# A change to a kernel

A Trainium2 kernel in raw Bass. Each change is traced through the code before it is run; then its result is given, and at the end why.

## The inputs

From the reference program:

~~~python
D_MODEL = 1024
BATCH = 1
SEQ = 256
DEPTH = 1
N_MEM = 256
HEAD_DIM = 64
N_GMLP_GROUPS = 6
N_FOX_HEADS = 6
N_MEM_HEADS = 4
D_GMLP = N_GMLP_GROUPS * HEAD_DIM
D_FOX = N_FOX_HEADS * HEAD_DIM
D_MEMQ = N_MEM_HEADS * HEAD_DIM
D_MIX = D_GMLP + D_FOX + D_MEMQ
D_IN = 2 * D_GMLP + 3 * D_FOX + N_FOX_HEADS + D_MEMQ
CHUNK = 128
Q_BLOCK = 128
D_FF = 4 * D_MODEL
RMS_EPS = 1e-6
NEG_INF = -1e30
DEPTH_2 = 2
N_MIXERS = 2
A_HEADS = 16
A_KV_HEADS = 2
A_HEAD_DIM = 64
WINDOW = 128
BLOCK = 128
NUM_BUCKETS = 32
MAX_DISTANCE = 128
B_HEADS = 16
Q_LORA = 256
KV_LORA = 128
QK_NOPE = 64
QK_ROPE = 32
V_DIM = 64
ROPE_BASE = 10000.0
D_FF_2 = 2816
EPS = 1e-6
NEG = -1e30
N_A_LAYERS = (DEPTH_2 + 1) // 2
N_B_LAYERS = DEPTH_2 // 2
A_IN_COLS = (A_HEADS + 2 * A_KV_HEADS) * A_HEAD_DIM
B_IN_COLS = Q_LORA + KV_LORA + QK_ROPE
_drawn_inputs = setup_inputs
def setup_inputs(seed=0):
    out = dict(first_inputs(seed))
    for name, value in second_inputs(seed + 1).items():
        if name != "x":
            out[name + "_2"] = value
    return out
def setup_inputs(seed=0):
    import zlib
    import numpy as np
    out = dict(_drawn_inputs(seed))
    spreads = {}
    factors = {'norm_mem': 8.0,
     'gmlp_v_norm': 3.056,
     'ffn_norm1_2': 3.314,
     'mix_norm_2': 3.024,
     'ffn_norm2_2': 3.421,
     'a_q_gain_2': 8.0,
     'a_k_gain_2': 8.0,
     'a_sinks_2': 4.31,
     'b_q_norm_2': 8.0,
     'b_kv_norm_2': 5.047,
     'b_q_gain_2': 8.0,
     'b_k_gain_2': 8.0}
    for name, (base, spread) in spreads.items():
        noise = np.random.default_rng([zlib.crc32(name.encode()), seed]).standard_normal(out[name].shape)
        drawn = base * np.exp(spread * noise) if base else spread * noise
        out[name] = __import__('jax').numpy.asarray(drawn.astype(out[name].dtype))
    for name, factor in factors.items():
        out[name] = (out[name] * factor).astype(out[name].dtype)
    return out
~~~

## The kernel

This version passes the check below. Parts that the changes do not touch are left out, as marked.

~~~python
import math
from contextlib import ExitStack
import concourse.bass as bass
from concourse import mybir
F32 = mybir.dt.float32
F32R = mybir.dt.float32r
I32 = mybir.dt.int32
ALU = mybir.AluOpType
ACT = mybir.ActivationFunctionType
AX = mybir.AxisListType
P = 128
TT = 2
TOK = TT * P
D = 1024
KD = D // P
# ... lines 16 to 22 left out
def build(nc, i, out):
    blocks = []
    first = {}
# ... lines 26 to 52 left out
        first[stage] = len(blocks)
# ... lines 54 to 69 left out
    if "MB" in STAGES:
        first["b_in"] = len(blocks)
# ... lines 72 to 83 left out
    with ExitStack() as ctx:
# ... lines 85 to 92 left out
        h_hi = sb("h_hi", [P, KD, TOK], F32R)
        h_lo = sb("h_lo", [P, KD, TOK], F32R)
# ... lines 95 to 98 left out
        act_hi = sb("act_hi", [P, 3, 512], F32R)
        act_lo = sb("act_lo", [P, 3, 512], F32R)
# ... lines 101 to 105 left out
        ident = sb("ident", [P, P])
# ... lines 107 to 113 left out
        ps = ctx.enter_context(nc.psum_tensor("ps", [P, 8, 512], F32))
        landed = [sem(f"landed{s}") for s in range(RAW)]
        hi_ready = sem("hi_ready")
        lo_ready = sem("lo_ready")
        block_used = sem("block_used")
# ... lines 119 to 134 left out
        norm_rstd = sem("norm_rstd")
# ... lines 136 to 159 left out
        def parts(b):
            return view(w_hi, b % RING, shape(b)), view(w_lo, b % RING, shape(b))
        def load(b, source=None, turn=0):
            if b >= RAW:
                nc.sync.wait_ge(lo_ready, b - RAW + 1 + RAW * turn)
# ... lines 165 to 171 left out
        def round_block(b, turn=0):
            if b >= NB:
                return
            if b >= RING:
                nc.scalar.wait_ge(block_used, b - RING + 1 + RAW * turn)
            nc.scalar.wait_ge(landed[b % RAW], 16 * (b // RAW + 1) + 16 * turn)
            n = size(b)
            nc.scalar.copy(w_hi[:, b % RING, 0:n], raw[:, b % RAW, 0:n]).then_inc(hi_ready, 1)
        def split_block(b, turn=0):
            if b >= NB:
                return
            nc.vector.wait_ge(hi_ready, b + 1 + RAW * turn)
            n = size(b)
            nc.vector.tensor_tensor(w_lo[:, b % RING, 0:n], raw[:, b % RAW, 0:n],
                                    w_hi[:, b % RING, 0:n].bitcast(F32), ALU.subtract).then_inc(lo_ready, 1)
        QUARTERS = 4
        def split_quarter(b, quarter):
# ... lines 189 to 191 left out
            cols = slice(quarter * n, (quarter + 1) * n)
            last = nc.vector.tensor_tensor(w_lo[:, b % RING, cols], raw[:, b % RAW, cols],
                                           w_hi[:, b % RING, cols].bitcast(F32), ALU.subtract)
            if quarter == QUARTERS - 1:
                last.then_inc(lo_ready, 1)
        def product(to, still, moving, start, stop):
            nc.tensor.matmul(to, still[0], moving[0], start=start, stop=False, skip_group_check=True)
            nc.tensor.matmul(to, still[0], moving[1], start=False, stop=False, skip_group_check=True)
            return nc.tensor.matmul(to, still[1], moving[0], start=False, stop=stop, skip_group_check=True)
        def features_out(b, to, kn=KD, turn=0, wait_h=None):
            nc.tensor.wait_ge(lo_ready, b + 1 + RAW * turn)
            hi, lo = parts(b)
            k_n, cols = shape(b)
            for f in range(cols // P):
                for k in range(k_n):
                    if wait_h is not None and f == 0 and k % 2 == 0:
                        nc.tensor.wait_ge(h_lo_ready, wait_h + k // 2 + 1)
# ... lines 209 to 217 stand in the diff
                if before and t == order[1]:
                    before()
                for c in range(0, cols, 512):
                    w = min(512, cols - c)
                    for k in range(k_n):
                        if wait_h is not None and t == order[0] and c == 0 and k % 2 == 0:
# ... lines 224 to 230 stand in the diff
            last.then_inc(block_used, 1)
        def y_bank(r, t):
            return (6, 0)[t] if STAGES[r][0] == "M" else 4 + 2 * t
        def turn_bank(n):
            return 2 if n in (2, 5, 8) else 0
        squares = {"h": 0, "y": 0}
        def junk_free():
            if squares["h"]:
                nc.scalar.wait_ge(sumsq_ready, squares["h"])
            if squares["y"]:
                nc.scalar.wait_ge(y_sumsq, squares["y"])
# ... lines 242 to 250 left out
        def rsqrt_pool(to, sums_of, count, done, eps=EPS, negate=False):
            n = sums_of.shape[1]
            pool_then(nc.gpsimd.tensor_scalar(to, sums_of, 1.0 / count, eps, ALU.mult, ALU.add))
            last = nc.gpsimd.tensor_tensor(to, to, halves[:, 0:n], ALU.pow)
            if negate:
                pool_then(last)
                last = nc.gpsimd.tensor_scalar(to, to, -1.0, None, ALU.mult)
            last.then_inc(done, 1)
        def norm_pool(n):
            for t in range(TT):
                c = 2 * n + t
                nc.gpsimd.wait_ge(sumsq_ready, c + 1)
                rsqrt_pool(rstd[:, c:c + 1], sums[:, c:c + 1], D, norm_rstd)
# ... lines 264 to 268 left out
        def norm_vector_diag(n):
            for t in range(TT):
                c = 2 * n + t
                nc.vector.wait_ge(norm_rstd, c + 1)
# ... lines 273 to 277 left out
                nc.vector.tensor_scalar(diag[:, t, :], ident[:, :], rstd[:, c:c + 1], None, ALU.mult).then_inc(diag_ready, 1)
        def norm_tensor_turn(n, source):
            for t in range(TT):
                nc.tensor.wait_ge(diag_ready, 2 * n + t + 1)
                for k in range(KD):
                    col = (k % 2) * TOK + t * P
                    last = nc.tensor.matmul(ps[:, k // 2, col:col + P], source[:, t, k * P:(k + 1) * P], diag[:, t, :],
# ... lines 285 to 289 left out
        def plain_tensor_turn(n):
            for t in range(TT):
                for half in range(2):
                    nc.tensor.wait_ge(x_ready, x_halves(n - 2, t, half))
                    for k in range(4 * half, 4 * half + 4):
                        col = (k % 2) * TOK + t * P
                        last = nc.tensor.transpose(ps[:, turn_bank(n) + k // 2, col:col + P], x[:, t, k * P:(k + 1) * P], ident[:, :])
# ... lines 297 to 300 left out
        FEED = {2: 0, 3: 1, 5: 2, 6: 3, 8: 4}
# ... lines 302 to 306 left out
        row_of_both = row[:, :].unsqueeze(1).to_broadcast([P, 2, TOK])
        def row_vector_diag(n):
            for t in range(TT):
                nc.vector.wait_ge(norm_rstd, 2 * n + t + 1)
                nc.vector.tensor_scalar(y_scale[:, t:t + 1], token_scale(n, t), 0.5, None, ALU.mult)
                last = nc.vector.tensor_scalar(diag[:, t, :], ident[:, :], token_scale(n, t), None, ALU.mult)
            last.then_inc(row_diag_ready, 1)
        def row_tensor(n):
            nc.tensor.wait_ge(row_diag_ready, FEED[n] + 1)
# ... lines 316 to 318 left out
        def row_vector_copy(n):
            nc.vector.wait_ge(row_psum, FEED[n] + 1)
            nc.vector.tensor_copy(row[:, :], ps[:, 3, 0:TOK]).then_inc(row_ready, 1)
            nc.vector.wait_ge(row_ready, FEED[n] + 1)
        def times_row(to, bank):
            return nc.vector.tensor_tensor(to.rearrange("p (f t) -> p f t", f=2), ps[:, bank, :].rearrange("p (f t) -> p f t", f=2),
# ... lines 325 to 327 left out
        def norm_scalar_round(n):
            for j in range(4):
                nc.scalar.wait_ge(h_psum, 4 * n + j + 1)
                for half in range(2):
                    k = 2 * j + half
                    last = nc.scalar.activation(h_hi[:, k, :], ps[:, turn_bank(n) + j, half * TOK:(half + 1) * TOK], ACT.Copy, scale=norm_gain(n, k))
                last.then_inc(h_hi_ready, 1)
        def norm_vector_split(n):
            for j in range(4):
                nc.vector.wait_ge(h_hi_ready, 4 * n + j + 1)
                for half in range(2):
                    k = 2 * j + half
                    last = nc.vector.scalar_tensor_tensor(h_lo[:, k, :], ps[:, turn_bank(n) + j, half * TOK:(half + 1) * TOK], norm_gain(n, k),
                                                          h_hi[:, k, :].bitcast(F32), ALU.mult, ALU.subtract)
# ... lines 342 to 346 left out
        def y_wait(engine, r, t):
            if t == 0:
                engine.wait_ge(y_tile, 2 * r + 1)
            else:
                engine.wait_ge(block_used, y_block(r) + 1)
        def add_scaled(r, scale):
            for t in range(TT):
                for half in range(2):
# ... lines 355 to 358 left out
                    cols = slice(512 * half, 512 * half + 512)
                    nc.vector.scalar_tensor_tensor(x[:, t, cols], ps[:, y_bank(r, t) + half, :], y_scale[:, t:t + 1] if scale is None else scale,
                                                   x[:, t, cols], ALU.mult, ALU.add).then_inc(x_ready, 1)
# ... lines 362 to 368 left out
        def add_normed_vector(r, m):
            nc.vector.wait_ge(post_gain_landed, 16 * (m + 1))
            for t in range(TT):
# ... lines 372 to 376 left out
                for half in range(2):
                    cols = slice(512 * half, 512 * half + 512)
                    nc.vector.scalar_tensor_tensor(x[:, t, cols], xn[:, t, cols], rstd[:, c:c + 1], x[:, t, cols],
# ... lines 380 to 429 left out
        def turn_tensor(pair):
# ... lines 431 to 433 left out
            for h in pair:
                nc.tensor.wait_ge(prob_ready, h.e + 1)
                for s in range(TT):
                    for t in range(s if h.causal else 0, TT):
                        col = s * TOK + t * P - (s * P if h.causal else 0)
                        last = nc.tensor.transpose(ps[:, 2 + h.e % 2, col:col + P], h.weights(t)[:, s * P:(s + 1) * P], ident[:, :])
# ... lines 440 to 468 left out
        def out_rows(r, b, tile, t, begin, end):
            nc.tensor.wait_ge(lo_ready, b + 1)
            hi, lo = parts(b)
            still = h_hi[:, tile, t * P:(t + 1) * P], h_lo[:, tile, t * P:(t + 1) * P]
            for half in range(2):
                cols = slice(half * 512, (half + 1) * 512)
                last = product(ps[:, y_bank(r, t) + half, :], still, (hi[:, tile % 2, cols], lo[:, tile % 2, cols]), begin, end)
# ... lines 476 to 487 left out
        def turned_scalar(h):
# ... lines 489 to 493 left out
            nc.scalar.copy(prob_t[:, e % 2, 0:n], ps[:, 2 + e % 2, 0:n]).then_inc(turned_ready, 1)
        def out_scalar(h):
            nc.scalar.wait_ge(o_psum, h.e + 1)
            nc.scalar.copy(h_hi[:, h.tile, :], ps[:, 4 + h.e // 2 % 2, 0:TOK]).then_inc(o_hi_ready, 1)
# ... lines 498 to 532 left out
        def out_vector(h):
            pair = h.e // 2
            nc.vector.wait_ge(o_hi_ready, pair + 1)
            nc.vector.tensor_tensor(h_lo[:, h.tile, :], ps[:, 4 + pair % 2, 0:TOK], h_hi[:, h.tile, :].bitcast(F32),
                                    ALU.subtract).then_inc(o_lo_ready, 1)
# ... lines 538 to 595 left out
        PROJ_TO = [km, vm, uv[:, :, 0:256], uv[:, :, 256:512], uv[:, :, 512:768], fqk[:, 0:2, :], fqk[:, 2:4, :],
# ... lines 597 to 615 left out
        table_hi, table_lo = act_lo[:, 0, 0:P], act_lo[:, 0, P:2 * P]
# ... lines 617 to 619 left out
        hot = [act_hi[:, :, :].rearrange("p a b -> p (a b)")[:, 0:PAIRS],
               act_lo[:, :, :].rearrange("p a b -> p (a b)")[:, 2 * P:2 * P + PAIRS]]
# ... lines 622 to 639 left out
        def dist_pool(c):
# ... lines 641 to 644 left out
            query = window[:, 127 + 8 * c:135 + 8 * c].unsqueeze(2).to_broadcast([P, 8, P])
            nc.gpsimd.tensor_tensor(dist.rearrange("p (j u) -> p j u", j=8), query, key, ALU.subtract).then_inc(dist_ready, 1)
# ... lines 647 to 652 left out
        def bias_tensor(c):
# ... lines 654 to 656 left out
            for half in range(2):
                to, marks = ps[:, 2 * (c % 2) + half, :], hot[c % 2][:, half * 512:(half + 1) * 512]
                nc.tensor.matmul(to, table_hi, marks, start=True, stop=False, skip_group_check=True)
                last = nc.tensor.matmul(to, table_lo, marks, start=False, stop=True, skip_group_check=True)
            last.then_inc(bias_psum, 1)
        def bias_scalar(c):
# ... lines 663 to 665 left out
            nc.scalar.copy(staged[c % 2][0:64, :], ps[0:64, 2 * (c % 2):2 * (c % 2) + 2, :].rearrange("p b c -> p (b c)")).then_inc(bias_out, 1)
# ... lines 667 to 703 left out
        def head_a(h):
            r = (h % 2) * HD
            g = h // 8
            return Head(E_A + h, lambda t: qt_a[r:r + HD, h // 2, t * P:(t + 1) * P], lambda n: kt_a[r:r + HD, g, 0:n],
                        lambda s: kva[:, s, P + g * HD:P + (g + 1) * HD],
                        lambda t: bias[:, h % BR, t * P:3 * P if t else P], lambda t: -1.0, h // 2, r, prob_causal, sink=sinks[:, h:h + 1],
                        wait_tensor=lambda: nc.tensor.wait_ge(a_turned_out, 2 + h // 4), minus_sink=minus_sinks[:, h:h + 1],
                        wait_vector=lambda: nc.vector.wait_ge(bias_landed[h % BR], 32 * (h // BR + 1)))
        heads_a = [head_a(h) for h in range(AH)]
        BH, QK = 16, 96
        qb = carve(0, TT, BH * QK)
# ... lines 715 to 720 stand in the diff
        kc = scratch[:, :].rearrange("p (t h d) -> p t h d", t=TT, h=BH)
        ss_q, ss_k, minus_rs_q, rs_k = (small[:, 32 * n:32 * n + 32] for n in range(4))
        q_sq = [arena[:, 8704:10240], arena[:, 7168:8704]]
        EARLY = 10
        EARLY_KEYS = 8
        def q_at(t, h):
            return t * EARLY + h if h < EARLY else TT * EARLY + t * (BH - EARLY) + h - EARLY
        ss_c, rs_c = sums[:, 48:54], rstd[:, 48:52]
        cos, sin = (keep[:, 32 * n:32 * n + 32].rearrange("p (t c) -> p t c", t=TT) for n in range(2))
        gq, gk = keep[:, 64:160], keep[:, 160:256]
        qb_col, kb_col = keep[0:QK, 512:513], keep[0:QK, 513:514]
        rot = {name: keep[:, 256 + 32 * n:288 + 32 * n].rearrange("p (t c) -> p t c", t=TT)
# ... lines 733 to 743 left out
        c_squares = sem("c_squares")
        c_rstd = sem("c_rstd")
        cn_ready = sem("cn_ready")
        c_turned = sem("c_turned")
        c_hi = sem("c_hi")
        c_lo = sem("c_lo")
        up_half = sem("up_half")
        up_scalar = sem("up_scalar")
        up_vector = sem("up_vector")
# ... lines 753 to 772 left out
        def turn_qk_tensor(h):
# ... lines 774 to 781 left out
            for t in range(TT):
                nc.tensor.transpose(ps[0:QK, 6 + h % 2, t * P:(t + 1) * P], qb[:, t, h * QK:(h + 1) * QK], ident[:, :])
                last = nc.tensor.transpose(ps[0:QK, 6 + h % 2, TOK + t * P:TOK + (t + 1) * P], kc[:, t, h, :], ident[:, :])
# ... lines 785 to 793 left out
        def rope_queries(engine, then, tiles, h0, h1, buffers, done):
            for t in tiles:
                q = qb[:, t, :].rearrange("p (h d) -> p h d", h=BH)
                q1, q2 = q[:, h0:h1, HD:HD + 16], q[:, h0:h1, HD + 16:QK]
                a, b = buffers
                def turn(name):
                    return rot[name][:, t, :].unsqueeze(1).to_broadcast([P, h1 - h0, 16])
# ... lines 801 to 804 left out
                engine.tensor_tensor(q1, q1, b, ALU.subtract)
# ... lines 806 to 818 left out
        def hidden_bank(bank):
            return lambda f: ps[:, bank, f * TOK:(f + 1) * TOK]
        def second_product(st, b, s, buf, begin, end, turn=0, per=0):
            nc.tensor.wait_ge(hidden_lo[st], s + 1 + per * turn)
            nc.tensor.wait_ge(lo_ready, b + 1 + RAW * turn)
            hi, lo = parts(b)
            for f, t in ((0, 0), (1, 0), (0, 1), (1, 1)) if end else ((0, 0), (0, 1), (1, 0), (1, 1)):
                c = f * TOK + t * P
                still = act_hi[:, buf, c:c + P], act_lo[:, buf, c:c + P]
                for half in range(2):
                    cols = slice(half * 512, (half + 1) * 512)
                    last = product(ps[:, 4 + 2 * t + half, :], still, (hi[:, f, cols], lo[:, f, cols]),
# ... lines 831 to 833 left out
            last.then_inc(block_used, 1)
        def round_hidden(st, s, buf, down_block, turn=0, per=0):
            nc.scalar.wait_ge(hidden_ready[st], s + 1 + per * turn)
            if down_block is not None:
                nc.scalar.wait_ge(block_used, down_block + 1 + RAW * turn)
            nc.scalar.copy(act_hi[:, buf, :], act[:, buf, :]).then_inc(hidden_hi[st], 1)
        def split_hidden(st, s, buf, turn=0, per=0):
            nc.vector.wait_ge(hidden_hi[st], s + 1 + per * turn)
            nc.vector.tensor_tensor(act_lo[:, buf, :], act[:, buf, :], act_hi[:, buf, :].bitcast(F32),
                                    ALU.subtract).then_inc(hidden_lo[st], 1)
# ... lines 844 to 847 left out
        def relu_tensor(s, turn=0):
# ... lines 849 to 857 left out
        def relu_scalar(s, turn=0):
            round_hidden("F0", s, s % 3, b_down(s - 3) if s >= 3 else None, turn, 3)
            if s:
                round_block(b_up(s) + 3, turn)
                round_block(b_up(s) + 4, turn)
            else:
                round_block(b_up(0) + 3)
        def relu_vector(s, turn=0):
            nc.vector.wait_ge(block_used, b_up(s) + 1 + RAW * turn)
# ... lines 867 to 870 left out
            if s:
                split_block(b_up(s) + 3, turn)
            split_hidden("F0", s, s % 3, turn, 3)
            if s < I0 - 1:
                split_block(b_up(s) + (4 if s else 3), turn)
# ... lines 876 to 879 left out
        def relu_load(s, turn=0):
# ... lines 881 to 900 left out
        def swiglu_load(st, s, turn=0):
# ... lines 902 to 906 left out
        def swiglu_tensor(st, n, s, turn=0):
# ... lines 908 to 910 left out
            if s == 1:
                nc.tensor.wait_ge(row_ready, FEED[n] + 1)
# ... lines 913 to 917 left out
        def swiglu_scalar(st, s, turn=0):
            round_block(b_gate(st, s) + 3, turn)
            nc.scalar.wait_ge(gate_scaled[st], s + 1 + 2 * turn)
            nc.scalar.activation(tanh_g[:, s % 2, :], gate[:, s % 2, :], ACT.Tanh, scale=0.5).then_inc(tanh_ready[st], 1)
            round_block(b_upper(st, s) + 3, turn)
            round_hidden(st, s, s % 2, b_lower(st, s - 2) if s >= 2 else None, turn, 2)
            if s:
                round_block(b_upper(st, s) + 4, turn)
        def swiglu_vector(st, s, turn=0):
            nc.vector.wait_ge(block_used, b_gate(st, s) + 1 + RAW * turn)
            times_row(gate[:, s % 2, :], s % 2).then_inc(gate_scaled[st], 1)
            split_block(b_gate(st, s) + 3, turn)
# ... lines 930 to 932 left out
            nc.vector.wait_ge(block_used, b_upper(st, s) + 1 + RAW * turn)
# ... lines 934 to 936 left out
            split_block(b_upper(st, s) + 3, turn)
            split_hidden(st, s, s % 2, turn, 2)
            if 0 < s < I1 - 1:
                split_block(b_upper(st, s) + 4, turn)
# ... lines 941 to 951 left out
        def _(pool):
            pool_then(nc.gpsimd.memset(ident[:, :], 1.0))
            pool_then(nc.gpsimd.affine_select(out=ident[:, :], in_=ident[:, :], compare_op=ALU.is_equal, fill=0.0,
# ... lines 955 to 988 left out
            nc.gpsimd.dma_start(decay.rearrange("p h c -> p (h c)"),
                                decays.rearrange("h c -> (h c)").unsqueeze(0).to_broadcast([P, H1 * TOK])).then_inc(decay_landed, 16)
# ... lines 991 to 1001 left out
            if "MA" in STAGES:
                pool.wait_ge(x_ready, 4)
                nc.gpsimd.dma_start(sinks, i["a_sinks_2"][0:1, :].to_broadcast([P, AH])).then_inc(a_small, 16)
                for r in range(2):
                    rows_of = slice(r * HD, (r + 1) * HD)
# ... lines 1007 to 1022 left out
            if "MB" in STAGES:
# ... lines 1024 to 1031 left out
                pool.wait_ge(c_squares, 2)
                rsqrt_pool(rs_c[:, 2:4], ss_c[:, 2:4], P, c_rstd)
                pool.wait_ge(c_squares, 6)
# ... lines 1035 to 1045 left out
                early = slice(0, TT * EARLY)
                rsqrt_pool(minus_rs_q[:, early], ss_q[:, early], 1, qk_rstd, eps=QK * EPS, negate=True)
                pool.wait_ge(q_sums, 2)
                late = slice(TT * EARLY, TT * BH)
# ... lines 1050 to 1056 left out
        def _(sp):
# ... lines 1058 to 1108 left out
            if "MB" in STAGES:
                for b in range(first["b_in"], first["b_out"] + 4):
# ... lines 1111 to 1119 left out
        def _(scalar):
            norm_scalar_sums(0, mem, lambda e, t: e.wait_ge(mem_landed[t], 16))
            round_block(0)
            scalar.wait_ge(gain_psum, 1)
            nc.scalar.copy(gain_col[:, :], ps[:, 7, 0:GAIN_ROWS]).then_inc(gain_ready, 1)
            scalar.wait_ge(gain_ready, 1)
            norm_scalar_round(0)
            round_block(1)
            norm_scalar_sums(1, x, lambda e, t: e.wait_ge(x_landed, 16))
            round_block(2)
            def project_out(p):
                scalar.wait_ge(block_used, first["kv"] + p + 1)
                to = PROJ_TO[p]
                n = to.shape[2]
                nc.scalar.copy(to, ps[:, 4 + p % 4, :].rearrange("p (a b) -> p a b", a=2)[:, :, 0:n]).then_inc(proj_out, 1)
            for p in range(11):
# ... lines 1136 to 1142 left out
                round_block(p + 3)
                if p == 1:
                    scalar.wait_ge(table_landed, 80)
                    nc.scalar.copy(table_hi, table).then_inc(table_hi_ready, 1)
# ... lines 1147 to 1156 left out
            nc.scalar.copy(ws_t[:, 0:4, :], ps[:, 7, :].rearrange("p (g t) -> p g t", g=4)).then_inc(ws_t_ready, 1)
            nc.scalar.copy(ws_t[:, 4:6, :], ps[:, 5, 0:256].rearrange("p (g t) -> p g t", g=2)).then_inc(ws_t_ready, 1)
            nc.scalar.copy(bs_t, ps[:, 5, 256:262]).then_inc(ws_t_ready, 1)
            scalar.wait_ge(ct_psum, 1)
            nc.scalar.activation(nct, ps[0:6, 4, 0:256], ACT.Copy, scale=-8.0).then_inc(nct_ready, 1)
            def gated_round(n):
                if n == 3:
                    scalar.wait_ge(oa_psum, 1)
                    nc.scalar.copy(h_hi[:, 0:2, :], ps[:, 6, :].rearrange("p (k t) -> p k t", k=2)).then_inc(oa_hi, 1)
                    nc.scalar.copy(h_hi[:, 2, :], ps[:, 7, 0:256]).then_inc(oa_hi, 1)
                if n == 6:
                    round_block(first["out"] + 3)
            attention_scalar(heads_m1, gated_round)
            for b in range(first["out"] + 1, first["out"] + 3):
                round_block(b + 3)
            scalar.wait_ge(canvas_written[1], 32 * CHUNKS)
            def norm_scalar(n, r, late):
# ... lines 1174 to 1178 left out
                round_block(late)
# ... lines 1180 to 1191 left out
            if "MA" in STAGES:
                norm_scalar(4, 2, late_block("F1"))
                def turned_a(p):
# ... lines 1195 to 1198 left out
                    to = qt_a[:, 2 * p - 2:2 * p, :] if p else kt_a[:, :, :]
                    nc.scalar.activation(to, ps[:, A_TURN_BANK[p], :].rearrange("p (k t) -> p k t", k=2), ACT.Copy,
                                         scale=q_col if p else k_col).then_inc(a_turned_out, 1)
                for p in range(5):
                    b = first["a_in"] + p
                    scalar.wait_ge(block_used, b + 1)
                    bank = ps[:, 4 + p % 4, :]
                    to = qa[:, :, 256 * p - 256:256 * p] if p else kva
                    if p == 0:
                        scalar.wait_ge(norm_rstd, 10)
                    for t in range(TT):
                        last = nc.scalar.activation(to[:, t, :], bank[:, 256 * t:256 * t + 256], ACT.Copy, scale=token_scale(4, t))
# ... lines 1211 to 1213 left out
                    for t in range(TT):
                        last = nc.scalar.activation(sq_a[:, p % 2, 256 * t:256 * t + 256], bank[:, 256 * t:256 * t + 256], ACT.Square,
                                                    scale=token_scale(4, t))
                    last.then_inc(a_squares, 1)
                    if p < 4:
                        round_block(b + 3)
                    if p >= 2:
                        turned_a(p - 2)
                round_block(first["a_in"] + 7)
                def late_turned(n):
                    if n in (1, 2):
                        turned_a(n + 2)
                    if n == 9:
                        round_block(first["a_out"] + 3)
                attention_scalar(heads_a, late_turned)
                for b in range(first["a_out"] + 1, first["a_out"] + 3):
                    round_block(b + 3)
# ... lines 1231 to 1233 left out
            if "MB" in STAGES:
# ... lines 1235 to 1237 left out
                for p, (kinds, c0, w) in enumerate(((((2, 256, 384), (4, 384, 416)), 256, 160), (((0, 0, 256),), 0, 256))):
                    b = first["b_in"] + p
                    scalar.wait_ge(block_used, b + 1)
                    bank = ps[:, 4 + p, :].rearrange("p (t c) -> p t c", t=TT)
                    if p == 0:
                        scalar.wait_ge(norm_rstd, 16)
                    for t in range(TT):
                        last = nc.scalar.activation(cb[:, t, c0:c0 + w], bank[:, t, 0:w], ACT.Copy, scale=token_scale(7, t))
                    last.then_inc(c_out, 1)
                    for at, begin, end in kinds:
                        for t in range(TT):
                            if t:
                                scalar.wait_ge(c_squares, counted)
# ... lines 1251 to 1269 stand in the diff
                for t in range(TT):
                    if t:
                        scalar.wait_ge(block_used, up + 2)
                    else:
                        scalar.wait_ge(up_half, 2)
                    bank = ps[:, 2 + 2 * t:4 + 2 * t, :].rearrange("p b c -> p (b c)")
                    nc.scalar.copy(qb[:, t, 0:1024], bank).then_inc(up_scalar, 1)
                    nc.scalar.activation(q_sq[t][:, 0:1024], bank, ACT.Square).then_inc(q_squares, 1)
                scalar.wait_ge(block_used, up + 3)
                nc.scalar.copy(qb[:, :, 1024:1536], ps[:, 0:2, :]).then_inc(up_scalar, 1)
                for t in range(TT):
                    nc.scalar.activation(q_sq[t][:, 1024:1536], ps[:, t, :], ACT.Square).then_inc(q_squares, 1)
                round_block(up + 3)
                round_block(up + 4)
# ... lines 1284 to 1287 left out
                round_block(up + 5)
                def next_pair(n):
                    turned_qk_scalar(2 * n + 2)
                    turned_qk_scalar(2 * n + 3)
                    if n == 9:
                        round_block(first["b_out"] + 3)
                attention_scalar(heads_b, next_pair)
                for b in range(first["b_out"] + 1, first["b_out"] + 3):
                    round_block(b + 3)
# ... lines 1297 to 1299 left out
        def _(vector):
# ... lines 1301 to 1316 left out
            split_block(0)
            norm_vector_split(0)
            split_block(1)
            norm_vector_diag(1)
            split_block(2)
# ... lines 1322 to 1350 left out
            for p in range(11):
# ... lines 1352 to 1363 left out
                split_block(p + 3)
                if p == 1:
                    hot_vector(0)
                    vector.wait_ge(table_hi_ready, 1)
                    nc.vector.tensor_tensor(table_lo, table, table_hi.bitcast(F32), ALU.subtract).then_inc(table_ready, 1)
                if p == 2:
                    angles()
                if p == 4:
                    vector.wait_ge(sin_ready, 2)
                    for name, (g, at, by) in {"q1c": (gq, 0, cos), "q2s": (gq, 16, sin), "q2c": (gq, 16, cos), "q1s": (gq, 0, sin),
                                              "k1c": (gk, 0, cos), "k2s": (gk, 16, sin), "k2c": (gk, 16, cos), "k1s": (gk, 0, sin)}.items():
                        last = nc.vector.tensor_tensor(rot[name], by, g[:, HD + at:HD + at + 16].unsqueeze(1).to_broadcast([P, TT, 16]), ALU.mult)
# ... lines 1376 to 1381 left out
                if p == 9:
                    vector.wait_ge(gate_log, 1)
                    nc.vector.tensor_tensor(lf, gmin, ge, ALU.subtract).then_inc(lf_ready, 1)
                    gelu(3)
            def gated_split(n):
                if n == 1:
                    vector.wait_ge(mixed_psum, 1)
                    for t in range(TT):
                        for g in range(G):
                            c = slice(g * HD, (g + 1) * HD)
                            last = nc.vector.scalar_tensor_tensor(oa[:, t, c], ps[:, 6 + t, c], bs_t[:, g:g + 1], uv[:, t, c], ALU.add, ALU.mult)
                    last.then_inc(oa_ready, 1)
                if n == 3:
                    for a, (h, bank) in enumerate(((slice(0, 2), ps[:, 6, :]), (slice(2, 3), ps[:, 7, 0:256]))):
                        vector.wait_ge(oa_hi, a + 1)
                        nc.vector.tensor_tensor(h_lo[:, h, :], bank.rearrange("p (k t) -> p k t", t=TOK), h_hi[:, h, :].bitcast(F32),
                                                ALU.subtract).then_inc(oa_lo, 1)
                if n == 7:
                    split_block(first["out"] + 3)
            attention_vector(heads_m1, gated_split)
            split_block(first["out"] + 4)
# ... lines 1403 to 1408 stand in the diff
                split_block(late)
                if n in FEED:
                    row_vector_copy(n)
            if "F0" in STAGES:
                norm_vector(2, first["out"] + 6)
                relu_steps(vector, relu_vector)
                add_normed_vector(1, 1)
            def late_block(st):
                return first[st] + 3 * I1 + 2
            def ffn_vector(st, n, r, late):
                norm_vector(n, late)
# ... lines 1420 to 1423 left out
            if "MA" in STAGES:
# ... lines 1425 to 1428 left out
                def scale_heads(p):
                    vector.wait_ge(a_rstd, p + 1)
                    for t in range(TT):
                        rs = rs_a[:, 8 * p + 4 * t:8 * p + 4 * t + 4]
                        if p:
                            v = qa[:, t, 256 * p - 256:256 * p].rearrange("p (h d) -> p h d", h=4)
                            last = nc.vector.tensor_tensor(v, v, rs.unsqueeze(2).to_broadcast([P, 4, HD]), ALU.mult)
                        else:
                            for twin in range(2):
                                last = nc.vector.tensor_tensor(kd[:, t, :].rearrange("p (g w d) -> p g w d", g=2, w=2)[:, :, twin, :],
                                                               kva[:, t, 0:P].rearrange("p (g d) -> p g d", g=2),
                                                               rs[:, 0:2].unsqueeze(2).to_broadcast([P, 2, HD]), ALU.mult)
                    last.then_inc(a_scaled, 1)
                for p in range(5):
# ... lines 1443 to 1445 left out
                    if p < 4:
                        split_block(first["a_in"] + p + 3)
                    if p:
                        scale_heads(p - 1)
                split_block(first["a_in"] + 7)
                def between_a(n):
                    if n == 1:
                        scale_heads(4)
                    if n == 10:
                        split_block(first["a_out"] + 3)
                attention_vector(heads_a, between_a)
                split_block(first["a_out"] + 4)
                add_scaled(3, 1.0)
            if "F2" in STAGES:
                ffn_vector("F2", 5, 4, first["a_out"] + 6)
                ffn_vector("F3", 6, 5, late_block("F2"))
            if "MB" in STAGES:
                norm_vector(7, late_block("F3"))
                vector.wait_ge(b_small, 64)
                def latent(n, at, cols):
                    vector.wait_ge(c_rstd, n)
                    vector.wait_ge(c_out, n)
                    for t in range(TT):
# ... lines 1469 to 1482 stand in the diff
                nc.vector.tensor_tensor(ks[1], kr[1], rot["k2s"], ALU.mult)
                nc.vector.tensor_tensor(kr[0], kr[0], rot["k1c"], ALU.mult)
# ... lines 1485 to 1491 stand in the diff
                    of = ss_k[:, t * BH:(t + 1) * BH]
                    dve_then(nc.vector.tensor_reduce(of, kc[:, t, :, 0:HD], AX.X, ALU.add))
                    nc.vector.tensor_scalar(of, of, ss_c[:, 4 + t:5 + t], None, ALU.add).then_inc(k_sums, 1)
                def whole_keys(t, h0, h1):
                    vector.wait_ge(qk_rstd, t + 1)
                    if t == 0:
                        vector.wait_ge(up_scalar, 1)
                    else:
                        vector.wait_ge(up_vector, 1)
                    rs = rs_k[:, t * BH + h0:t * BH + h1].unsqueeze(2)
                    nc.vector.tensor_tensor(kc[:, t, h0:h1, 0:HD], kvb[:, t, :].rearrange("p (h c) -> p h c", h=BH)[:, h0:h1, 0:HD],
                                            rs.to_broadcast([P, h1 - h0, HD]), ALU.mult)
                    nc.vector.tensor_tensor(kc[:, t, h0:h1, HD:QK], cb[:, t, 384:416].unsqueeze(1).to_broadcast([P, h1 - h0, 32]),
                                            rs.to_broadcast([P, h1 - h0, 32]), ALU.mult).then_inc(kc_ready, 1)
                def query_sums(t, h0, h1):
# ... lines 1507 to 1515 stand in the diff
                query_sums(0, 0, EARLY)
                whole_keys(1, 0, EARLY_KEYS)
                vector.wait_ge(up_scalar, 3)
                vector.wait_ge(q_squares, 2)
                n = EARLY * 16
                rope_queries(nc.vector, dve_then, (1,), 0, EARLY,
                             [flat_act[:, 1024 + a:1024 + a + n].rearrange("p (h c) -> p h c", c=16) for a in (0, n)], q_roped)
                query_sums(1, 0, EARLY).then_inc(q_sums, 1)
                vector.wait_ge(q_squares, 4)
                for t in range(TT):
                    last = query_sums(t, EARLY, BH)
                last.then_inc(q_sums, 1)
                def between_vector(n):
                    if n < TT:
                        whole_keys(n, EARLY_KEYS, BH)
                    if 2 <= n < 8:
                        for q in (2 * n - 4, 2 * n - 3):
                            split_quarter(up + 3 + q // QUARTERS, q % QUARTERS)
                    if n == 10:
                        split_block(first["b_out"] + 3)
                attention_vector(heads_b, between_vector)
                split_block(first["b_out"] + 4)
# ... lines 1538 to 1541 left out
        def _(tensor):
            tensor.wait_ge(tables_ready, 1)
            tensor.wait_ge(gain_landed, 16 * len(gain_sources))
            nc.tensor.transpose(ps[:, 7, 0:GAIN_ROWS], gain_rows[:, :], ident[0:GAIN_ROWS, 0:GAIN_ROWS]).then_inc(gain_psum, 1)
            norm_tensor_turn(0, mem)
            def project(p):
# ... lines 1548 to 1553 left out
                else:
                    tokens_out(b, lambda t, c, w: ps[:, 4 + p % 4, t * TOK + c:t * TOK + c + w], wait_h=wait_h)
# ... lines 1556 to 1568 left out
            for g in range(G):
                nc.tensor.transpose(ps[:, 7 - g // 4 * 2, g % 4 * P:(g % 4 + 1) * P], ws[:, g, :], ident[:, :])
            nc.tensor.transpose(ps[:, 5, 256:262], bs, ident[0:6, 0:6]).then_inc(ws_psum, 1)
# ... lines 1572 to 1576 left out
            def gated_turn(n):
# ... lines 1578 to 1586 left out
                if n == 2:
                    tensor.wait_ge(oa_ready, 1)
                    for k in range(3):
                        for t in range(TT):
                            last = nc.tensor.transpose(ps[:, 6 + k // 2, k % 2 * TOK + t * P:k % 2 * TOK + (t + 1) * P],
                                                       oa[:, t, k * P:(k + 1) * P], ident[:, :])
# ... lines 1593 to 1596 left out
            def early_rows_m1(n):
# ... lines 1598 to 1601 left out
                if n == 5:
                    tensor.wait_ge(negmax_ready, E_A)
                    out_m1(0, 1)
                    out_m1(1, 1).then_inc(block_used, 1)
# ... lines 1606 to 1611 left out
            out_m1(7, 1).then_inc(block_used, 1)
# ... lines 1613 to 1617 left out
            last.then_inc(block_used, 1)
# ... lines 1619 to 1624 left out
            last.then_inc(block_used, 1)
            def out_pair(stage, pair, t):
# ... lines 1627 to 1629 left out
                if pair % 2 and t == TT - 1:
                    last.then_inc(block_used, 1)
# ... lines 1632 to 1645 left out
            if "MA" in STAGES:
                plain_tensor_turn(4)
                def turn_a(p):
# ... lines 1649 to 1651 left out
                    for k in range(2):
                        for t in range(TT):
                            c = k * P
                            source = qa[:, t, 256 * (p - 1) + c:256 * (p - 1) + c + P] if p else kd[:, t, c:c + P]
                            last = nc.tensor.transpose(ps[:, A_TURN_BANK[p], k * TOK + t * P:k * TOK + (t + 1) * P], source, ident[:, :])
                    last.then_inc(a_turned, 1)
                for p in range(5):
                    if p >= 4:
                        tensor.wait_ge(a_squares, p - 3)
                    tokens_out(first["a_in"] + p, lambda t, c, w: ps[:, 4 + p % 4, t * TOK + c:t * TOK + c + w],
# ... lines 1662 to 1680 left out
                        out_pair("a_out", 1, 1)
                    if n == 9:
                        out_pair("a_out", 2, 1)
                        out_pair("a_out", 3, 0)
                        out_pair("a_out", 3, 1)
                        out_pair("a_out", 4, 0)
                        out_pair("a_out", 4, 1)
                attention_tensor(heads_a, late_turns, early_rows_a)
                late_rows("a_out")
            if "F2" in STAGES:
                ffn_tensor("F2", 5)
# ... lines 1692 to 1717 stand in the diff
                tensor.wait_ge(q_roped, 1)
                turn_qk_tensor(0)
                turn_qk_tensor(1)
                def next_pair(n):
                    turn_qk_tensor(2 * n + 2)
                    turn_qk_tensor(2 * n + 3)
                def early_rows_b(n):
                    if n == 7:
                        out_pair("b_out", 0, 0)
                        out_pair("b_out", 1, 0)
                    if n == 8:
# ... lines 1729 to 1763 left out
~~~

## The check

Each version is built for the chip and then run in the instruction-level simulator with its race detector on. The run must end, and the outputs must be finite and agree with the reference within bounds. A version can fail by a data race, a semaphore race, a deadlock, NaN or inf, wrong values, a read of memory that it has not written, or a refusal by the build. The simulator fills memory that was never written with NaN and refuses most reads of bytes that still belong to an earlier tile. The race detector takes semaphore waits and drains, with what follows from them, as order. Queue order serves between TensorE's matmuls and transposes, except in the row-tile case below; on another engine it does not order a compute instruction's write after an earlier compute instruction's read, whatever the distance. It also counts as data races, when nothing orders them, two engines on one PSUM bank and 32-partition quadrant, reads included; two matmuls from different row tiles of one tiling mode into one bank and quadrant; and two Pool instructions in which different Q7 cores both read or both write the same 16 partitions, the cores being counted from each operand's start partition. A wait on an engine's compute instruction covers its earlier compute instructions. Most reads of SBUF or PSUM bytes last written under another tensor's name are refused, padding included.

## Change 1, to the kernel above

~~~diff
--- before.py
+++ after.py
@@ -209,9 +209,10 @@
                     last = product(to(f), (hi[:, k, f * P:(f + 1) * P], lo[:, k, f * P:(f + 1) * P]),
                                    (h_hi[:, k, :], h_lo[:, k, :]), k == 0, k == k_n - 1)
             last.then_inc(block_used, 1)
-        def tokens_out(b, to, turn=0, wait_h=None, h0=0, wait_k=None, half_done=None, before=None, half_count=1):
+        def tokens_out(b, to, turn=0, wait_h=None, held=None, wait_k=None, half_done=None, before=None, half_count=1):
             nc.tensor.wait_ge(lo_ready, b + 1 + RAW * turn)
             hi, lo = parts(b)
+            held_hi, held_lo = held or (h_hi, h_lo)
             k_n, cols = shape(b)
             order = (1, 0) if wait_k is not None else (0, 1)
             for t in order:
@@ -224,7 +225,7 @@
                             nc.tensor.wait_ge(h_lo_ready, wait_h + k // 2 + 1)
                         if wait_k is not None and t == order[0] and c == 0:
                             wait_k(k)
-                        last = product(to(t, c, w), (h_hi[:, h0 + k, t * P:(t + 1) * P], h_lo[:, h0 + k, t * P:(t + 1) * P]),
+                        last = product(to(t, c, w), (held_hi[:, k, t * P:(t + 1) * P], held_lo[:, k, t * P:(t + 1) * P]),
                                        (hi[:, k, c:c + w], lo[:, k, c:c + w]), k == 0, k == k_n - 1)
                 if half_done and t == 0:
                     last.then_inc(half_done, half_count)
@@ -715,6 +716,8 @@
         kvb = carve(3072, TT, BH * P)
         qk_t = arena[0:QK, 7168:8192].rearrange("p (b c) -> p b c", b=2)
         c_gain = carve(8192, 384)
+        kv_hi, kv_lo = (a[:, 2, 0:TOK].unsqueeze(1) for a in (act_hi, act_lo))
+        lq_hi, lq_lo = (a[:, 1, :].rearrange("p (k t) -> p k t", k=2) for a in (act_hi, act_lo))
         flat_act = act[:, :, :].rearrange("p a b -> p (a b)")
         cb = flat_act[:, 0:832].rearrange("p (t c) -> p t c", t=TT)
         cn = arena[:, 9932:10700].rearrange("p (t c) -> p t c", t=TT)
@@ -1251,19 +1254,20 @@
                             counted += 1
                             nc.scalar.activation(junk[:, begin:end], bank[:, t, begin - c0:end - c0], ACT.Square, scale=token_scale(7, t),
                                                  accum_out=ss_c[:, at + t:at + t + 1]).then_inc(c_squares, 1)
-                    if p:
+                    if p == 0:
+                        round_block(b + 3)
                         scalar.wait_ge(c_turned, 1)
-                        nc.scalar.copy(h_hi[:, 2, :], ps[:, 7, 0:TOK]).then_inc(c_hi, 1)
-                    round_block(b + 3)
+                        nc.scalar.copy(kv_hi, ps[:, 7, 0:TOK].unsqueeze(1)).then_inc(c_hi, 1)
                 up = first["b_up"]
                 def heads_of(ap):
                     return ap.rearrange("p (h c) -> p h c", h=BH)[:, :, 0:HD]
                 scalar.wait_ge(up_half, 1)
                 bank = ps[:, 0:4, :].rearrange("p b c -> p (b c)")
                 nc.scalar.copy(kvb[:, 0, :], bank).then_inc(up_scalar, 1)
+                scalar.wait_ge(c_turned, 2)
+                nc.scalar.copy(lq_hi, ps[:, 7, :].rearrange("p (k t) -> p k t", k=2)).then_inc(c_hi, 1)
                 nc.scalar.activation(kc[:, 0, :, 0:HD], heads_of(bank), ACT.Square).then_inc(k_squares, 1)
-                scalar.wait_ge(c_turned, 2)
-                nc.scalar.copy(h_hi[:, 0:2, :], ps[:, 0, :].rearrange("p (k t) -> p k t", k=2)).then_inc(c_hi, 1)
+                round_block(first["b_in"] + 4)
                 scalar.wait_ge(up_vector, 1)
                 scalar.wait_ge(c_squares, 6)
                 nc.scalar.activation(kc[:, 1, :, 0:HD], heads_of(kvb[:, 1, :]), ACT.Square).then_inc(k_squares, 1)
@@ -1403,6 +1407,8 @@
             add_normed_vector(0, 0)
             def norm_vector(n, late):
                 norm_vector_split(n)
+                if n not in FEED:
+                    vector.wait_ge(norm_rstd, 2 * n + 2)
                 split_block(late - 1)
                 if n in FEED:
                     row_vector_diag(n)
@@ -1469,14 +1475,12 @@
                         last = nc.vector.scalar_tensor_tensor(cn[:, t, cols], cb[:, t, cols], rs_c[:, at + t:at + t + 1],
                                                               c_gain[:, cols], ALU.mult, ALU.mult)
                     last.then_inc(cn_ready, 1)
-                def split_latent(n, h, bank):
+                def split_latent(n, hi, lo, bank):
                     vector.wait_ge(c_hi, n)
-                    nc.vector.tensor_tensor(h_lo[:, h, :], bank.rearrange("p (k t) -> p k t", t=TOK), h_hi[:, h, :].bitcast(F32),
-                                            ALU.subtract).then_inc(c_lo, 1)
+                    nc.vector.tensor_tensor(lo, bank.rearrange("p (k t) -> p k t", t=TOK), hi.bitcast(F32), ALU.subtract).then_inc(c_lo, 1)
                 latent(1, 2, slice(256, 384))
+                split_latent(1, kv_hi, kv_lo, ps[:, 7, 0:TOK])
                 split_block(first["b_in"] + 3)
-                split_latent(1, slice(2, 3), ps[:, 7, 0:TOK])
-                latent(2, 0, slice(0, 256))
                 kr = [cb[:, :, 384 + 16 * n:400 + 16 * n] for n in range(2)]
                 ks = [flat_act[:, 832 + 32 * n:864 + 32 * n].rearrange("p (t c) -> p t c", t=TT) for n in range(2)]
                 nc.vector.tensor_tensor(ks[0], kr[0], rot["k1s"], ALU.mult)
@@ -1485,7 +1489,8 @@
                 dve_then(nc.vector.tensor_tensor(kr[1], kr[1], rot["k2c"], ALU.mult))
                 nc.vector.tensor_tensor(kr[0], kr[0], ks[1], ALU.subtract)
                 dve_then(nc.vector.tensor_tensor(kr[1], kr[1], ks[0], ALU.add))
-                split_block(first["b_in"] + 4)
+                latent(2, 0, slice(0, 256))
+                split_latent(2, lq_hi, lq_lo, ps[:, 7, :])
                 up = first["b_up"]
                 def key_sums(t):
                     vector.wait_ge(k_squares, t + 1)
@@ -1507,9 +1512,9 @@
                     return nc.vector.tensor_reduce(ss_q[:, q_at(t, h0):q_at(t, h0) + h1 - h0],
                                                    q_sq[t][:, h0 * QK:h1 * QK].rearrange("p (h d) -> p h d", d=QK), AX.X, ALU.add)
                 key_sums(0)
-                split_latent(2, slice(0, 2), ps[:, 0, :])
                 vector.wait_ge(block_used, up + 1)
                 nc.vector.tensor_copy(kvb[:, 1, :], ps[:, 4:8, :].rearrange("p b c -> p (b c)")).then_inc(up_vector, 1)
+                split_block(first["b_in"] + 4)
                 key_sums(1)
                 whole_keys(0, 0, EARLY_KEYS)
                 vector.wait_ge(q_squares, 1)
@@ -1692,26 +1697,38 @@
                 ffn_tensor("F3", 6)
             if "MB" in STAGES:
                 plain_tensor_turn(7)
-                for p in range(2):
-                    tokens_out(first["b_in"] + p, lambda t, c, w: ps[:, 4 + p, t * TOK + c:t * TOK + c + w],
-                               wait_h=28 if p == 0 else None)
-                def turn_latent(n, chunks, bank):
+                def turn_latent(n, chunks):
                     tensor.wait_ge(cn_ready, n)
                     for k in chunks:
                         for t in range(TT):
                             col = (k - chunks[0]) * TOK + t * P
-                            last = nc.tensor.transpose(ps[:, bank, col:col + P], cn[:, t, k * P:(k + 1) * P], ident[:, :])
+                            last = nc.tensor.transpose(ps[:, 7, col:col + P], cn[:, t, k * P:(k + 1) * P], ident[:, :])
                     last.then_inc(c_turned, 1)
-                    tensor.wait_ge(c_lo, n)
+                for p in range(2):
+                    tokens_out(first["b_in"] + p, lambda t, c, w: ps[:, 4 + p, t * TOK + c:t * TOK + c + w],
+                               wait_h=28 if p == 0 else None, before=(lambda: turn_latent(1, [2])) if p else None)
                 up = first["b_up"]
-                turn_latent(1, [2], 7)
-                tokens_out(up, lambda t, c, w: ps[:, 4 * t + c // 512, 0:w], h0=2, half_done=up_half,
-                           before=lambda: tensor.wait_ge(c_squares, 6))
+                def keys_values(t, c):
+                    hi, lo = parts(up)
+                    cols = slice(512 * c, 512 * c + 512)
+                    return product(ps[:, 4 * t + c, :], (kv_hi[:, 0, t * P:(t + 1) * P], kv_lo[:, 0, t * P:(t + 1) * P]),
+                                   (hi[:, 0, cols], lo[:, 0, cols]), True, True)
+                tensor.wait_ge(c_lo, 1)
+                tensor.wait_ge(lo_ready, up + 1)
+                for c in range(4):
+                    last = keys_values(0, c)
+                last.then_inc(up_half, 1)
+                tensor.wait_ge(c_squares, 6)
+                keys_values(1, 0)
+                keys_values(1, 1)
+                turn_latent(2, [0, 1])
+                keys_values(1, 2)
+                tensor.wait_ge(c_lo, 2)
+                keys_values(1, 3).then_inc(block_used, 1)
                 tensor.wait_ge(k_squares, 1)
-                turn_latent(2, [0, 1], 0)
                 tokens_out(up + 1, lambda t, c, w: ps[:, 2 + 2 * t + c // 512, 0:w], half_done=up_half,
-                           before=lambda: tensor.wait_ge(up_vector, 1))
-                tokens_out(up + 2, lambda t, c, w: ps[:, t, 0:w])
+                           before=lambda: tensor.wait_ge(up_vector, 1), held=(lq_hi, lq_lo))
+                tokens_out(up + 2, lambda t, c, w: ps[:, t, 0:w], held=(lq_hi, lq_lo))
                 tensor.wait_ge(q_squares, 4)
                 tensor.wait_ge(kc_ready, 2)
                 tensor.wait_ge(q_roped_first, 1)
~~~

### Trace

1. Hunks in order.
- `tokens_out`: `h0` becomes `held`, a pair of stationary sources that defaults to `(h_hi, h_lo)`.
- New views: `kv_hi`/`kv_lo` = `act_hi`/`act_lo`[:, 2, 0:256] as [P,1,256]; `lq_hi`/`lq_lo` = [:, 1, :] as [P,2,256].
- Scalar: `round_block(b + 3)` for p = 0 precedes the `c_turned` 1 wait and the `kv_hi` copy from bank 7. p = 1 only evacuates bank 5. The `lq_hi` copy from bank 7 follows `up_scalar` 1, and `round_block(b_in + 4)` follows `k_squares` 1.
- `norm_vector`: wait on `norm_rstd` 2n+2 for n outside `FEED`.
- Vector: `split_latent(1)` precedes `split_block(b_in + 3)`; the rope of `kr` precedes `latent(2)`; `split_latent(2)` follows it; `split_block(b_in + 4)` comes after the `kvb` copy.
- Tensor: `turn_latent(1)` sits between the halves of b_in+1; the keys/values product is written out with `turn_latent(2)` inside; both turns use bank 7; `held` goes to up+1 and up+2.

2. Signature. The only printed caller with `h0` was the one replaced. Left-out callers are not visible. The old offset of 2 for the kv latent becomes index 0 of a one-block view, and the query latent keeps k = 0, 1. Block `up` has 128 rows and 2048 columns, so `k_n` is 1 and `hi[:, 0, cols]` with c = 0..3 covers it.

3. Operand legality. `ps[:, 7, 0:TOK].unsqueeze(1)` is [P,1,256], like `kv_hi`. The rearrange with t=TOK gives k = 1 for the first latent and k = 2 for the second, matching `kv_lo` and `lq_lo`. Vector takes one PSUM input (`bank`) and one SBUF input, and writes 4-byte data. `product` gives start on its first matmul and stop on its third, so `True, True` opens and closes each bank.

4. Are `act_hi`/`act_lo` buffers 1 and 2 still in use? F3 uses s % 2; with I1 = 2816/256 = 11, step s = 9 uses buffer 1. TensorE reads it in `second_product` before the MB turns. Scalar writes `lq_hi` after `c_turned` 2, a TensorE increment that covers earlier TensorE reads. TensorE had waited for `hidden_lo`, so vector's reads of `act_hi` are covered too. Vector writes `lq_lo` after `c_hi` 2, behind the same chain. Buffer 2 was last used for hidden data in F0, and `c_turned` 1 covers that. The names stay `act_hi` and `act_lo`, and each latent is written in full before its `c_lo`.

5. `norm_rstd` wait. Calls outside `FEED` are n = 4 (value 10) and n = 7 (value 16). `norm_pool` increments once per t, reaching 2n+2, and scalar waits for the same 10 and 16. Could pool wait for vector's later work? Its input is `sumsq_ready`, which comes from squares of x, and x is already complete. For n = 4, block a_in was split earlier: late-1 is a_in+1. The exact place of `norm_pool(4)` on Pool is left out; no printed line makes it depend on that split.

6. First turn. Tensor p = 0 writes bank 4, `block_used` = b_in+1. Scalar writes cb 256:416 (`c_out` 1) and four squares. Pool waits for `c_squares` 2 and gives `c_rstd` 1; vector gives `cn_ready` 1. Tensor does t = 0 of b_in+1 in bank 5, then `before()` at t = 1 transposes into bank 7. None of these producers needs the t = 1 half. Scalar's `round_block(b_in + 3)` fits the printed pattern of rounding b+3 after block b is used, so its slot is free. Its copy gives `c_hi` 1, then vector gives `c_lo` 1, and `hi_ready` b_in+4 is already on its way for the following split. Earlier reads of bank 7 by F3's `add_scaled` precede the x halves that `plain_tensor_turn(7)` waits for. The transpose does not disturb bank 5's bits, since a start clears only its own bank.

7. Tensor then waits for `c_lo` 1 and `lo_ready` up+1 = b_in+3. `norm_vector(7, late)` has late = b_in+2, so that block is split. `keys_values(0, c)` writes banks 0–3, whose readers in `norm_vector_split` are covered by `wait_h=28`, up to 32. The last one raises `up_half` to 1.

8. Reuse of banks 4 to 7. `tensor.wait_ge(c_squares, 6)` comes after every scalar read of banks 4 and 5: p = 0 gives four squares, p = 1 two. Then (1,0) and (1,1) go to banks 4 and 5. `turn_latent(2)` overwrites bank 7, whose scalar and vector reads precede `c_lo` 1. (1,2) uses bank 6 while scalar and vector read bank 7. `c_lo` 2 stands before (1,3), which writes bank 7. That wait closes the sharpest bank conflict.

9. Deadlock at the second turn? `cn_ready` 2 needs `c_rstd` 2 (pool after six squares) and `c_out` 2. Vector first needs only `hi_ready` b_in+4 and the rope. Scalar after p = 1 needs `up_half` 1, already given before tensor waits for `cn_ready` 2. It copies `kvb`, waits for `c_turned` 2 and gives `c_hi` 2. Vector goes from `latent(2)` straight to `split_latent(2)`, with no wait for `k_squares` between. The chain ends.

10. After it: scalar gives `k_squares` 1 and rounds b_in+4, whose slot predecessor b_in+1 is used. Vector does `key_sums(0)`, waits for `block_used` up+1, copies banks 4–7 and raises `up_vector`. Its `split_block(b_in + 4)` needs `hi_ready` b_in+5, issued by scalar before its own `up_vector` wait. Tensor's up+1 needs `lo_ready` b_in+4, up+2 needs b_in+5; both come. `block_used` counts stay one per block. RING, RAW and part of the SP loop are left out, but the round order is kept.

11. Banks for queries: up+1 t = 0 uses 2 and 3 after `k_squares` 1, which covers scalar's reads of 0–3. t = 1 uses 4 and 5 after `up_vector` 1. up+2 uses 0 and 1, also covered. `up_half` reaches 2 there as scalar expects.

12. Moved rope. It reads cb 384:416, written under `c_out` 1, which `latent(1)` waited for. Scalar's p = 1 writes cb 0:256, disjoint. Its internal instructions and `dve_then` calls are unchanged, and `latent(2)` touches neither `kr` nor `ks`.

13. Arena overlaps: `cn` (9932:10700) meets q_sq[0] columns 1024 up, and `c_gain` (8192:8576) meets q_sq[1] columns 1024 up. Both are written after `block_used` up+3, behind `c_lo` 2, hence after `latent(2)` and both turns.

14. No fault follows from the printed lines. The riskiest access is `keys_values(1, 3)` on bank 7, closed by `tensor.wait_ge(c_lo, 2)`; next is the reuse of `act_hi[:, 1]`, closed by `scalar.wait_ge(c_turned, 2)`. What remains is in left-out lines, chiefly Pool's position at n = 4 and the loads. A pass is forecast.

Verdict before the run: it passes the check (chance of passing: 87 in 100).

### Result

The version passed the check. It also gave the right result on a Trainium2 chip.

## Why change 1 passed

A near version failed with a data race:

~~~text
RaceCondition: Single-core race (core 0)
WRITE(h_hi) without proper synchronization with prior op READ(h_hi) which is PE instruction #6556, but this WRITE is only synchronized with PE instructions through #6548.
Prior Instruction I-9276 :  PE Matmult out=[dt.float32@ps_set+2816:[[4096, 128], [1, 256]]] in=[dt.float32r@w_lo_set+512:[[6144, 128], [1, 256]], dt.float32r@h_hi_set+640:[[2048, 128], [1, 128]]] start_tensor_calc=False stop_tensor_calc=False tile_size=(128, 128) tile_position=(0, 0) 
Current Instruction I-2021 : ACT TensorCopy wait:S[c_turned]>=1 out=[dt.float32r@h_hi_set+512:[[2048, 128], [1, 256]]] in=[dt.float32@ps_set+3584:[[4096, 128], [1, 256]]]  update:S[c_hi]++1
~~~

From that version to this one (the hunks that bear on the fault; 5 others are left out):

~~~diff
--- before.py
+++ after.py
@@ -716,4 +717,6 @@
         qk_t = arena[0:QK, 7168:8192].rearrange("p (b c) -> p b c", b=2)
         c_gain = carve(8192, 384)
+        kv_hi, kv_lo = (a[:, 2, 0:TOK].unsqueeze(1) for a in (act_hi, act_lo))
+        lq_hi, lq_lo = (a[:, 1, :].rearrange("p (k t) -> p k t", k=2) for a in (act_hi, act_lo))
         flat_act = act[:, :, :].rearrange("p a b -> p (a b)")
         cb = flat_act[:, 0:832].rearrange("p (t c) -> p t c", t=TT)
@@ -1255,5 +1258,5 @@
                         round_block(b + 3)
                         scalar.wait_ge(c_turned, 1)
-                        nc.scalar.copy(h_hi[:, 2, :], ps[:, 7, 0:TOK]).then_inc(c_hi, 1)
+                        nc.scalar.copy(kv_hi, ps[:, 7, 0:TOK].unsqueeze(1)).then_inc(c_hi, 1)
                 up = first["b_up"]
                 def heads_of(ap):
@@ -1473,10 +1476,9 @@
                                                               c_gain[:, cols], ALU.mult, ALU.mult)
                     last.then_inc(cn_ready, 1)
-                def split_latent(n, h, bank):
+                def split_latent(n, hi, lo, bank):
                     vector.wait_ge(c_hi, n)
-                    nc.vector.tensor_tensor(h_lo[:, h, :], bank.rearrange("p (k t) -> p k t", t=TOK), h_hi[:, h, :].bitcast(F32),
-                                            ALU.subtract).then_inc(c_lo, 1)
+                    nc.vector.tensor_tensor(lo, bank.rearrange("p (k t) -> p k t", t=TOK), hi.bitcast(F32), ALU.subtract).then_inc(c_lo, 1)
                 latent(1, 2, slice(256, 384))
-                split_latent(1, slice(2, 3), ps[:, 7, 0:TOK])
+                split_latent(1, kv_hi, kv_lo, ps[:, 7, 0:TOK])
                 split_block(first["b_in"] + 3)
                 kr = [cb[:, :, 384 + 16 * n:400 + 16 * n] for n in range(2)]
@@ -1710,5 +1712,5 @@
                     hi, lo = parts(up)
                     cols = slice(512 * c, 512 * c + 512)
-                    return product(ps[:, 4 * t + c, :], (h_hi[:, 2, t * P:(t + 1) * P], h_lo[:, 2, t * P:(t + 1) * P]),
+                    return product(ps[:, 4 * t + c, :], (kv_hi[:, 0, t * P:(t + 1) * P], kv_lo[:, 0, t * P:(t + 1) * P]),
                                    (hi[:, 0, cols], lo[:, 0, cols]), True, True)
                 tensor.wait_ge(c_lo, 1)
~~~

Block `first["b_in"] + 1` now calls `turn_latent(1, [2])` through `before` between its halves, so `c_turned` reaches 1 before the t = 1 matmuls. Those matmuls still read `h_hi` and `h_lo`.

In the near version scalar then wrote `h_hi[:, 2, :]`. The message names the pair. The output offset 2816 = 5 × 512 + 256 is bank 5, t = 1. The read `h_hi_set+640` = 2 × 256 + 128 is k = 2, t = 1, with `w_lo` moving. Within that half k = 0 and k = 1 take six matmuls, and the `w_lo` matmul of k = 2 is the eighth. 6548 + 8 = 6556, so #6548 is likely the transpose that raised `c_turned`.

The rule, from the message and the check: a wait on a TensorE instruction covers only it and earlier ones. Here `kv_hi`, `kv_lo` are `a[:, 2, 0:TOK]` of `act_hi`, `act_lo`, which the running product does not read. Their earlier TensorE readers were issued before the turn. `keys_values` reads the same views after `tensor.wait_ge(c_lo, 1)`.

The second latent was not the reported pair: `c_turned` 2 is raised after the whole block. The version also gave the right result on the chip.

The trace in hindsight. The forecast was right. Step 4 decided it: it shows buffers 1 and 2 of `act_hi`, `act_lo` free once `c_turned` is met. It never says that `h_hi` is still being read at `c_turned` 1, which is what the move avoids; step 6 placed the turn between the halves but asked mainly about producers. Step 14 ranked bank 7 first instead. Step 5 rested on the left-out place of `norm_pool(4)`, step 9 on the left-out increment of `c_rstd` to 2, step 10 on the left-out RING and RAW. The pass settles the doubts on Pool's position and the loads for this build.

To carry over. When a semaphore-raising TensorE instruction is moved into the middle of a product, check what the remaining matmuls still read: a writer released by that semaphore needs a destination outside those operands or a later wait.
